# A change to a kernel

A Trainium2 kernel in Tile for eight cores. Each change is traced through the code before it is run; then its result is given, and at the end why.

## The inputs

From the reference program:

~~~python
D_MODEL = 1024
BATCH = 1
SEQ = 2048
DEPTH = 1
CHUNK = 64
MIX_WIDTH = D_MODEL
ATTN_WIDTH = MIX_WIDTH // 2
SGU_WIDTH = MIX_WIDTH - ATTN_WIDTH
HEAD_DIM = 64
N_HEADS = ATTN_WIDTH // HEAD_DIM
KV_HEADS = 2
GQA_GROUP = N_HEADS // KV_HEADS
WINDOW = 128
WINDOW_CHUNKS = WINDOW // CHUNK
ROPE_THETA = 10000.0
SGU_BLOCK = 128
SGU_GROUPS = 4
SGU_GROUP_DIM = SGU_WIDTH // SGU_GROUPS
Q_DIM = N_HEADS * HEAD_DIM
KV_DIM = KV_HEADS * HEAD_DIM
IN_DIM = Q_DIM + 2 * KV_DIM + 2 * SGU_WIDTH
D_FF = int(math.ceil((8 * D_MODEL / 3) / 256) * 256)
NORM_EPS = 1e-6
NEG_INF = -1e30
kernel_name = "hymba_swa_sink_gmlp_sandwich_block"
_drawn_inputs = setup_float32
def setup_float32(seed: int = 0) -> dict:
    key = jax.random.key(0)
    ks = jax.random.split(key, 18)
    f32 = jnp.float32
    def gain(k, n):
        return 1.0 + 0.05 * jax.random.normal(k, (DEPTH, n), f32)
    return {
        "x": jax.random.normal(ks[0], (BATCH, SEQ, D_MODEL), f32),
        "norm_mix_pre": gain(ks[1], D_MODEL),
        "norm_mix_post": gain(ks[2], D_MODEL),
        "w_in": jax.random.normal(ks[3], (DEPTH, D_MODEL, IN_DIM), f32) * D_MODEL ** -0.5,
        "attn_sinks": 0.5 * jax.random.normal(ks[4], (DEPTH, N_HEADS), f32),
        "sgu_ln_g": gain(ks[5], SGU_WIDTH),
        "sgu_ln_b": 0.02 * jax.random.normal(ks[6], (DEPTH, SGU_WIDTH), f32),
        "sgu_w": jax.random.normal(ks[7], (DEPTH, SGU_GROUPS, SGU_BLOCK, SGU_BLOCK), f32) * SGU_BLOCK ** -0.5,
        "sgu_b": 1.0 + 0.1 * jax.random.normal(ks[8], (DEPTH, SGU_GROUPS, SGU_BLOCK), f32),
        "norm_out_attn": gain(ks[9], ATTN_WIDTH),
        "norm_out_sgu": gain(ks[10], SGU_WIDTH),
        "w_out": jax.random.normal(ks[11], (DEPTH, MIX_WIDTH, D_MODEL), f32) * MIX_WIDTH ** -0.5,
        "norm_ffn_pre": gain(ks[12], D_MODEL),
        "norm_ffn_post": gain(ks[13], D_MODEL),
        "w_gate": jax.random.normal(ks[14], (DEPTH, D_MODEL, D_FF), f32) * D_MODEL ** -0.5,
        "w_up": jax.random.normal(ks[15], (DEPTH, D_MODEL, D_FF), f32) * D_MODEL ** -0.5,
        "w_down": jax.random.normal(ks[16], (DEPTH, D_FF, D_MODEL), f32) * D_FF ** -0.5,
    }
def setup_float32(seed=0):
    import zlib
    import numpy as np
    out = dict(_drawn_inputs(seed))
    spreads = {}
    factors = {'attn_sinks': 8.0, 'sgu_ln_g': 3.015, 'sgu_ln_b': 7.019}
    for name, (base, spread) in spreads.items():
        noise = np.random.default_rng([zlib.crc32(name.encode()), seed]).standard_normal(out[name].shape)
        drawn = base * np.exp(spread * noise) if base else spread * noise
        out[name] = __import__('jax').numpy.asarray(drawn.astype(out[name].dtype))
    for name, factor in factors.items():
        out[name] = (out[name] * factor).astype(out[name].dtype)
    return out
def setup_inputs():
    return {k: jnp.asarray(v).astype(jnp.bfloat16) for k, v in setup_float32(0).items()}
~~~

## The kernel

This version passes the check below. Lines that stand in the diff are not repeated here, as marked.

~~~python
# ... lines 1 to 18 stand in the diff
    pos = np.maximum(np.arange(-64, 2048), 0).astype(np.float32)
# ... lines 20 to 56 stand in the diff
            nc.sync.dma_start(xx[:], x[bass.ds(pid * 256 + t * 128, 128), :])
            xt.append(xx)
        xh = ap_.tile([64, D], BF, name="xh", tag="xh", bufs=1)
        nc.sync.dma_start(xh[:], x[bass.ds((pid * 256 + 1984) % 2048, 64), :])
        cs32 = []
        for t in range(3):
            c_ = cp.tile([128, 97], F32, name=f"cs32_{t}", tag=f"cs32_{t}")
            if t < 2:
                nc.sync.dma_start(c_[:], tbl[bass.ds(pid * 256 + 64 + t * 128, 128), :])
# ... lines 66 to 131 stand in the diff
            c_ = cp.tile([128, 96], BF, name=f"cs{t}", tag=f"cs{t}")
            nc.gpsimd.tensor_copy(c_[0:n], cs32[t][0:n, 0:96])
# ... lines 134 to 170 stand in the diff
        hk = ap_.tile([64, 128], BF, name="hk", bufs=1)
        nc.vector.tensor_tensor(hk[:], hm1[:], hm2[:], ALU.add)
        php = tp()
# ... lines 174 to 227 stand in the diff
                pT.append(pt_)
# ... lines 229 to 235 stand in the diff
                                         Vw[2 * t + c][:, g, :], start=True, stop=True)
                den = sm.tile([128, 4], F32, name="den", bufs=4)
                nc.vector.tensor_tensor(den[:].unsqueeze(2), pa[:, :, 64:65], es[:, 4 * g:4 * g + 4].unsqueeze(2), ALU.add)
# ... lines 239 to 245 stand in the diff
                nc.tensor.transpose(p[:, k, :], a[:, 128 * k:128 * k + 128], ident[:])
            nc.vector.tensor_tensor(mixT[t][:, 0:4, :], p[:, 0:4, :],
                                    gcol[:, 16:20].unsqueeze(2).to_broadcast([128, 4, 128]), ALU.mult)
        def proj(w, t):
            p = mm()
# ... lines 251 to 281 stand in the diff
                nc.tensor.transpose(p[:, k, :], s[:, 128 * k:128 * k + 128], ident[:])
# ... lines 283 to 335 stand in the diff
        for ch in range(6):
# ... lines 337 to 364 stand in the diff
~~~

## The check

Each version is built for the chip and then run in the instruction-level simulator with its race detector on. The run must end, and the outputs must be finite and agree with the reference within bounds. A version can fail by a data race, a semaphore race, a deadlock, NaN or inf, wrong values, a read of memory that it has not written, or a refusal by the build. The simulator fills memory that was never written with NaN and refuses most reads of bytes that still belong to an earlier tile. Tile gives a tile its slot at its first write; tiles of one tag take their slots in the order in which the code first writes them, while other ready work may be reordered; a deadlock over slots is found when the kernel is built.

## Change 1, to the kernel above

~~~diff
--- before.py
+++ after.py
@@ -1,18 +1,25 @@
+import contextlib
+import ml_dtypes
 import numpy as np
-import ml_dtypes
 import concourse.bass as bass
 import concourse.tile as tile
 from concourse import mybir
+from concourse.libnrt import (
+    PhysicalAddress,
+    get_dma_mask_from_physical,
+    logical_to_physical_core_id,
+)
 BF = mybir.dt.bfloat16
 F32 = mybir.dt.float32
 AF = mybir.ActivationFunctionType
 ALU = mybir.AluOpType
 AX = mybir.AxisListType
 D = 1024
-T = 256
 FF = 2816
 NFF = FF // 128
 EPS = 1e-6
+POOL = mybir.EngineType.Pool
+SP = mybir.EngineType.SP
 def input_shard_spec():
     return {}
 def _tables():
@@ -20,37 +27,46 @@
     inv = (1.0 / (np.float32(10000.0) ** (np.arange(0, 64, 2, dtype=np.float32) / np.float32(64)))).astype(np.float32)
     ang = pos[:, None] * inv[None, :]
     c, s = np.cos(ang), np.sin(ang)
-    rope = np.concatenate([c, -s, s], axis=1)
     mask = np.zeros((2112, 1), np.float32)
     mask[64:128] = -1e30
-    return np.concatenate([rope, mask], axis=1).astype(np.float32)
+    return np.concatenate([c, -s, s, mask], axis=1).astype(np.float32)
 def kernel(tc, ins, outs):
     nc = tc.nc
     out = outs[0]
     x = ins["x"][0]
-    w_in = ins["w_in"][0].rearrange("(k p) n -> p k n", p=128)
-    w_out = ins["w_out"][0].rearrange("(k p) n -> p k n", p=128)
-    w_gate = ins["w_gate"][0].rearrange("(k p) n -> p k n", p=128)
-    w_up = ins["w_up"][0].rearrange("(k p) n -> p k n", p=128)
-    w_down = ins["w_down"][0].rearrange("(k p) n -> p k n", p=128)
+    def kview(name):
+        return ins[name][0].rearrange("(k p) n -> p k n", p=128)
+    w_in, w_out, w_gate, w_up, w_down = map(kview, ("w_in", "w_out", "w_gate", "w_up", "w_down"))
     tbl = nc.inline_tensor(_tables(), name="ropetbl")
-    idt = nc.inline_tensor(np.eye(128, dtype=np.float32), name="identtbl")
+    idt = nc.inline_tensor(np.eye(128).astype(ml_dtypes.bfloat16), name="identtbl")
     pid = nc.sync.partition_id()
-    import contextlib
     with contextlib.ExitStack() as es_:
         cp = es_.enter_context(tc.sbuf_pool(name="const", bufs=1))
         wp = es_.enter_context(tc.sbuf_pool(name="wring", bufs=10))
         ap_ = es_.enter_context(tc.sbuf_pool(name="acts", bufs=2))
         sm = es_.enter_context(tc.sbuf_pool(name="small", bufs=2))
-        mmp = es_.enter_context(tc.psum_pool(name="mm", bufs=6))
+        mmp = es_.enter_context(tc.psum_pool(name="mm", bufs=4))
+        atp = es_.enter_context(tc.psum_pool(name="at", bufs=2))
         tpp = es_.enter_context(tc.psum_pool(name="tp", bufs=2))
         def mm():
             return mmp.tile([128, 512], F32, name="mm", tag="mm")
+        def at():
+            return atp.tile([128, 512], F32, name="at", tag="at")
         def tp():
             return tpp.tile([128, 8, 128], BF, name="tp", tag="tp")
-        wqkv = [cp.tile([128, 768], BF, name=f"wqkv{k}", tag=f"wqkv{k}") for k in range(8)]
+        ident = cp.tile([128, 128], BF, name="ident")
+        nc.scalar.dma_start(ident[:], idt[:, :])
+        prow = cp.tile([28, 128], BF, name="prow")
+        for (nm, lo, n) in (("norm_mix_pre", 0, 8), ("norm_ffn_pre", 8, 8), ("norm_out_attn", 16, 4),
+                            ("norm_out_sgu", 20, 4)):
+            nc.gpsimd.dma_start(prow[lo:lo + n, :], ins[nm][0].rearrange("(r c) -> r c", c=128))
+        nc.gpsimd.dma_start(prow[24:28, :], ins["sgu_b"][0])
+        sinkb = cp.tile([128, 8], BF, name="sinkb")
+        nc.gpsimd.dma_start(sinkb[:], ins["attn_sinks"][0:1, :].to_broadcast([128, 8]))
+        wq2 = [wp.tile([128, 4096], BF, name="w", tag="w") for _ in range(2)]
+        wqkv = [wq2[k // 4][:, 768 * (k % 4):768 * (k % 4) + 768] for k in range(8)]
         for k in range(8):
-            nc.scalar.dma_start(wqkv[k][:], w_in[:, k, 0:768])
+            nc.scalar.dma_start(wqkv[k], w_in[:, k, 0:768])
         xt = []
         for t in range(2):
             xx = ap_.tile([128, D], BF, name=f"x{t}", tag=f"x{t}", bufs=1)
@@ -66,66 +82,68 @@
             else:
                 nc.sync.dma_start(c_[0:64], tbl[bass.ds(pid * 256, 64), :])
             cs32.append(c_)
-        id32 = cp.tile([128, 128], F32, name="id32")
-        nc.gpsimd.dma_start(id32[:], idt[:, :])
-        ident = cp.tile([128, 128], BF, name="ident")
-        nc.vector.tensor_copy(ident[:], id32[:])
-        prow = cp.tile([28, 128], BF, name="prow")
-        for (nm, lo, n) in (("norm_mix_pre", 0, 8), ("norm_ffn_pre", 8, 8), ("norm_out_attn", 16, 4),
-                            ("norm_out_sgu", 20, 4)):
-            nc.gpsimd.dma_start(prow[lo:lo + n, :], ins[nm][0].rearrange("(r c) -> r c", c=128))
-        nc.gpsimd.dma_start(prow[24:28, :], ins["sgu_b"][0])
-        sw = cp.tile([128, 4, 128], BF, name="sw")
-        nc.gpsimd.dma_start(sw[:], ins["sgu_w"][0].rearrange("g i j -> i g j"))
-        sinkb = cp.tile([128, 8], BF, name="sinkb")
-        nc.gpsimd.dma_start(sinkb[:], ins["attn_sinks"][0:1, :].to_broadcast([128, 8]))
-        lng = cp.tile([128, 512], BF, name="lng")
-        nc.gpsimd.dma_start(lng[:], ins["sgu_ln_g"][0:1, :].to_broadcast([128, 512]))
-        lnb = cp.tile([128, 512], BF, name="lnb")
-        nc.gpsimd.dma_start(lnb[:], ins["sgu_ln_b"][0:1, :].to_broadcast([128, 512]))
-        gpm = cp.tile([128, D], BF, name="gpm")
-        nc.gpsimd.dma_start(gpm[:], ins["norm_mix_post"][0:1, :].to_broadcast([128, D]))
-        gpf = cp.tile([128, D], BF, name="gpf")
-        nc.gpsimd.dma_start(gpf[:], ins["norm_ffn_post"][0:1, :].to_broadcast([128, D]))
-        def wtile(name, a, b, n):
-            return wp.tile([128, a, n], BF, name=name, tag="w", padded_shape=None) if False else wp.tile([128, 4096], BF, name=name, tag="w")
         def wload(src, k0, k1, c0, c1):
             w = wp.tile([128, 4096], BF, name="w", tag="w")
             n = c1 - c0
             v = w[:, 0:(k1 - k0) * n].rearrange("p (k n) -> p k n", n=n)
             nc.sync.dma_start(v, src[:, k0:k1, c0:c1])
             return v
+        def bload(name, n):
+            t_ = cp.tile([128, n], BF, name=name + "_b")
+            nc.sync.dma_start(t_[:], ins[name][0:1, :].to_broadcast([128, n]))
+            return t_
         wv = wload(w_in, 0, 8, 1280, 1792)
+        sw = cp.tile([128, 4, 128], BF, name="sw")
+        nc.sync.dma_start(sw[:], ins["sgu_w"][0].rearrange("g i j -> i g j"))
+        lng = bload("sgu_ln_g", 512)
+        lnb = bload("sgu_ln_b", 512)
         wu = wload(w_in, 0, 8, 768, 1280)
-        wo = [wload(w_out, 4 * i, 4 * i + 4, 0, 1024) for i in range(2)]
+        wo = [wload(w_out, 0, 4, 0, 1024)]
+        gpm = bload("norm_mix_post", D)
+        wo.append(wload(w_out, 4, 8, 0, 1024))
         mhalf = cp.tile([128, 1], F32, name="mhalf")
-        nc.gpsimd.memset(mhalf[:], -0.5)
+        nc.vector.memset(mhalf[:], -0.5)
         dummy = cp.tile([128, 1], F32, name="dummy")
         nc.scalar.activation(dummy[:], mhalf[:], AF.Exp)
-        def rstd_from(ssq, n, np_=128):
+        wz = cp.tile([128, 512], BF, name="wz")
+        nc.vector.memset(wz[:], 0.0)
+        for i in range(9):
+            pz = at()
+            nc.tensor.matmul(pz[:], wz[:, 0:128], wz[:], start=True, stop=True)
+        ones64 = cp.tile([64, 64], BF, name="ones64")
+        nc.gpsimd.memset(ones64[:], 1.0)
+        def rstd_from(a, b=None, np_=128):
             ms = sm.tile([128, 1], F32, name="ms", tag="ms", bufs=8)
-            nc.gpsimd.tensor_scalar(ms[0:np_], ssq, 1.0 / n, EPS, ALU.mult, ALU.add)
+            if b is None:
+                nc.gpsimd.tensor_scalar(ms[0:np_], a, EPS, None, ALU.add)
+            else:
+                nc.gpsimd.tensor_scalar(ms[0:np_], a, b, EPS, ALU.add, ALU.add)
             r = sm.tile([128, 1], F32, name="rstd", tag="rstd", bufs=12)
             nc.gpsimd.tensor_tensor(r[0:np_], ms[0:np_], mhalf[0:np_], ALU.pow)
             return r
-        def sumsq(in_, np_=128, n=D):
-            junk = sm.tile([128, D], BF, name="junk", tag="junk", bufs=2)
+        def meansq(in_, n, np_=128, total=None):
+            junk = sm.tile([128, D], BF, name="junk", tag="junk", bufs=1)
             s = sm.tile([128, 1], F32, name="ssq", tag="ssq", bufs=8)
-            nc.scalar.activation(junk[0:np_, 0:n], in_, AF.Square, accum_out=s[0:np_])
+            nc.scalar.activation(junk[0:np_, 0:n], in_, AF.Square, scale=float((total or n) ** -0.5), accum_out=s[0:np_])
             return s
         pgt = tp()
         nc.tensor.transpose(pgt[:, 0, 0:28], prow[:], ident[0:28, 0:28])
         gcol = cp.tile([128, 28], F32, name="gcol")
         nc.vector.tensor_copy(gcol[:], pgt[:, 0, 0:28])
         xT = cp.tile([128, 8, 320], BF, name="xT")
-        for t, (src, off, n) in enumerate(((xt[0], 64, 128), (xt[1], 192, 128), (xh, 0, 64))):
+        def xtrans(src, off, n, split):
             p = tp()
             for k in range(8):
                 nc.tensor.transpose(p[:, k, 0:n], src[0:n, k * 128:(k + 1) * 128], ident[0:n, 0:n])
-            nc.vector.tensor_tensor(xT[:, :, off:off + n], p[:, :, 0:n],
-                                    gcol[:, 0:8].unsqueeze(2).to_broadcast([128, 8, n]), ALU.mult)
-        rs = [rstd_from(sumsq(xt[0][:])[:], D), rstd_from(sumsq(xt[1][:])[:], D),
-              rstd_from(sumsq(xh[:], 64)[0:64], D, 64)]
+            for (a, b) in split:
+                nc.vector.tensor_tensor(xT[:, a:b, off:off + n], p[:, a:b, 0:n],
+                                        gcol[:, a:b].unsqueeze(2).to_broadcast([128, b - a, n]), ALU.mult)
+        xtrans(xt[0], 64, 128, ((0, 4), (4, 8)))
+        xtrans(xh, 0, 64, ((0, 8),))
+        xtrans(xt[1], 192, 128, ((0, 4), (4, 8)))
+        rs = [rstd_from(meansq(xt[0][:], D)[:]), None, None]
+        rs[2] = rstd_from(meansq(xh[:], D, 64)[0:64], None, 64)
+        rs[1] = rstd_from(meansq(xt[1][:], D)[:])
         cs = []
         for t in range(3):
             n = 128 if t < 2 else 64
@@ -134,37 +152,62 @@
             cs.append(c_)
         sink8 = cp.tile([128, 8], F32, name="sink8")
         nc.gpsimd.tensor_scalar(sink8[:], sinkb[:], 8.0, None, ALU.mult)
-        swp = tp()
-        for g in range(4):
-            nc.tensor.transpose(swp[:, g, :], sw[:, g, :], ident[:])
-        swT = cp.tile([128, 4, 128], BF, name="swT")
-        nc.scalar.copy(swT[:], swp[:, 0:4, :])
-        nc.gpsimd.memset(swT[64:128, :, 0:64], 0.0)
-        pq = [mm() for _ in range(2)]
-        pkv = [mm() for _ in range(3)]
+        mkb = cp.tile([64, 128], BF, name="mkb")
+        nc.gpsimd.memset(mkb[:], 0.0)
+        nc.gpsimd.tensor_scalar(mkb[:, 0:64], mkb[:, 0:64], cs32[0][0:64, 96:97], None, ALU.add)
+        pkv2 = mm()
+        pq, pkv = [None, None], [pkv2[:, 0:256], pkv2[:, 256:512]]
+        def qkv(t):
+            pq[t] = mm()
+            for k in range(8):
+                lhs = xT[:, k, 64 + 128 * t:192 + 128 * t]
+                nc.tensor.matmul(pkv[t], lhs, wqkv[k][:, 512:768], start=k == 0, stop=k == 7)
+                nc.tensor.matmul(pq[t][:], lhs, wqkv[k][:, 0:512], start=k == 0, stop=k == 7)
+        qkv(0)
+        pkh = mm()
         for k in range(8):
-            st, sp = k == 0, k == 7
-            for t in range(2):
-                lhs = xT[:, k, 64 + 128 * t:192 + 128 * t]
-                nc.tensor.matmul(pq[t][:], lhs, wqkv[k][:, 0:512], start=st, stop=sp)
-                nc.tensor.matmul(pkv[t][:, 0:256], lhs, wqkv[k][:, 512:768], start=st, stop=sp)
-            nc.tensor.matmul(pkv[2][0:64, 0:256], xT[:, k, 0:64], wqkv[k][:, 512:768], start=st, stop=sp)
+            nc.tensor.matmul(pkh[0:64, 0:256], xT[:, k, 0:64], wqkv[k][:, 512:768], start=k == 0, stop=k == 7)
         kT = cp.tile([128, 320], BF, name="kT")
         Vw = [cp.tile([128, 2, 65], BF, name=f"Vw{i}", tag=f"Vw{i}") for i in range(4)]
         for i in range(4):
             nc.gpsimd.memset(Vw[i][:, :, 64:65], 1.0)
-        qT = []
+        qT = [None, None]
         def rope(src, c, n, nh, m1, m2):
             cosb = c[0:n, 0:32].unsqueeze(1).to_broadcast([n, 2 * nh, 32])
             nsin = c[0:n, 32:64].unsqueeze(1).to_broadcast([n, nh, 32])
             psin = c[0:n, 64:96].unsqueeze(1).to_broadcast([n, nh, 32])
             s4 = src.rearrange("p (h a d) -> p h a d", a=2, d=32)
             m4 = m2.rearrange("p (h a d) -> p h a d", a=2, d=32)
-            nc.vector.tensor_tensor(m1.rearrange("p (h d) -> p h d", d=32), src.rearrange("p (h d) -> p h d", d=32), cosb, ALU.mult)
             nc.vector.tensor_tensor(m4[:, :, 0, :], s4[:, :, 1, :], nsin, ALU.mult)
             nc.vector.tensor_tensor(m4[:, :, 1, :], s4[:, :, 0, :], psin, ALU.mult)
+            nc.vector.tensor_tensor(m1.rearrange("p (h d) -> p h d", d=32), src.rearrange("p (h d) -> p h d", d=32), cosb, ALU.mult)
+        def rope_tile(t):
+            qn = ap_.tile([128, 640], BF, name="qn")
+            nc.scalar.activation(qn[:, 512:640], pkv[t][:, 0:128], AF.Copy, scale=rs[t][:])
+            nc.scalar.activation(qn[:, 0:512], pq[t][:], AF.Copy, scale=rs[t][:])
+            nc.scalar.activation(Vw[2 * t + 1][:, :, 0:64], pkv[t][:, 128:256].rearrange("p (g d) -> p g d", d=64),
+                                 AF.Copy, scale=rs[t][:])
+            nc.gpsimd.tensor_copy(Vw[2 * t][64:128, :, 0:64], Vw[2 * t + 1][0:64, :, 0:64])
+            if t == 0:
+                nc.gpsimd.tensor_copy(Vw[2][0:64, :, 0:64], Vw[1][64:128, :, 0:64])
+            m1 = ap_.tile([128, 640], BF, name="m1")
+            m2 = ap_.tile([128, 640], BF, name="m2")
+            rope(qn[:], cs[t], 128, 10, m1[:], m2[:])
+            qr = ap_.tile([128, 5, 2, 64], BF, name="qr")
+            nc.vector.tensor_tensor(qr[:, 4].rearrange("p g d -> p (g d)"), m1[:, 512:640], m2[:, 512:640], ALU.add)
+            nc.vector.tensor_tensor(qr[:, 0:4].rearrange("p j g d -> p g j d"),
+                                    m1[:, 0:512].rearrange("p (g j d) -> p g j d", g=2, d=64),
+                                    m2[:, 0:512].rearrange("p (g j d) -> p g j d", g=2, d=64), ALU.add)
+            p = tp()
+            for j in (4, 0, 1, 2, 3):
+                nc.tensor.transpose(p[:, j, :], qr[:, j].rearrange("p g d -> p (g d)"), ident[:])
+            q_ = ap_.tile([128, 4, 128], BF, name="qT")
+            nc.vector.tensor_copy(kT[:, 64 + 128 * t:192 + 128 * t], p[:, 4, :])
+            nc.scalar.copy(q_[:], p[:, 0:4, :])
+            qT[t] = q_
+        rope_tile(0)
         hn = ap_.tile([64, 256], BF, name="hn", bufs=1)
-        nc.scalar.activation(hn[:], pkv[2][0:64, 0:256], AF.Copy, scale=rs[2][0:64])
+        nc.scalar.activation(hn[:], pkh[0:64, 0:256], AF.Copy, scale=rs[2][0:64])
         hm1 = ap_.tile([64, 128], BF, name="hm1", bufs=1)
         hm2 = ap_.tile([64, 128], BF, name="hm2", bufs=1)
         rope(hn[:, 0:128], cs[2], 64, 2, hm1[:], hm2[:])
@@ -174,54 +217,32 @@
         nc.tensor.transpose(php[:, 0, 0:64], hk[:], ident[0:64, 0:64])
         nc.vector.tensor_copy(kT[:, 0:64], php[:, 0, 0:64])
         nc.gpsimd.tensor_copy(Vw[0][0:64, :, 0:64], hn[:, 128:256].rearrange("p (g d) -> p g d", d=64))
-        for t in range(2):
-            qn = ap_.tile([128, 640], BF, name="qn")
-            nc.scalar.activation(qn[:, 0:512], pq[t][:], AF.Copy, scale=rs[t][:])
-            nc.scalar.activation(qn[:, 512:640], pkv[t][:, 0:128], AF.Copy, scale=rs[t][:])
-            nc.scalar.activation(Vw[2 * t + 1][:, :, 0:64], pkv[t][:, 128:256].rearrange("p (g d) -> p g d", d=64),
-                                 AF.Copy, scale=rs[t][:])
-            nc.gpsimd.tensor_copy(Vw[2 * t][64:128, :, 0:64], Vw[2 * t + 1][0:64, :, 0:64])
-            if t == 0:
-                nc.gpsimd.tensor_copy(Vw[2][0:64, :, 0:64], Vw[1][64:128, :, 0:64])
-            m1 = ap_.tile([128, 640], BF, name="m1")
-            m2 = ap_.tile([128, 640], BF, name="m2")
-            rope(qn[:], cs[t], 128, 10, m1[:], m2[:])
-            qr = ap_.tile([128, 5, 2, 64], BF, name="qr")
-            nc.vector.tensor_tensor(qr[:, 0:4].rearrange("p j g d -> p g j d"),
-                                    m1[:, 0:512].rearrange("p (g j d) -> p g j d", g=2, d=64),
-                                    m2[:, 0:512].rearrange("p (g j d) -> p g j d", g=2, d=64), ALU.add)
-            nc.vector.tensor_tensor(qr[:, 4].rearrange("p g d -> p (g d)"), m1[:, 512:640], m2[:, 512:640], ALU.add)
-            p = tp()
-            for j in range(5):
-                nc.tensor.transpose(p[:, j, :], qr[:, j].rearrange("p g d -> p (g d)"), ident[:])
-            q_ = ap_.tile([128, 4, 128], BF, name="qT")
-            nc.scalar.copy(q_[:], p[:, 0:4, :])
-            nc.vector.tensor_copy(kT[:, 64 + 128 * t:192 + 128 * t], p[:, 4, :])
-            qT.append(q_)
+        qkv(1)
         mixT = [ap_.tile([128, 8, 128], BF, name="mixT") for _ in range(2)]
         def attention(t):
             es = sm.tile([128, 8], F32, name="es")
             pT = []
             ptp = tp()
             for g in range(2):
-                ps = mm()[:].rearrange("p (j k) -> p j k", j=4)
+                ps = at()[:].rearrange("p (j k) -> p j k", j=4)
                 for j in range(4):
                     for c in range(2):
+                        masked = t == 0 and c == 0
+                        if masked:
+                            nc.tensor.matmul(ps[0:64, j, :], ones64[:], mkb[:], start=True, stop=False)
                         nc.tensor.matmul(ps[64 * c:64 * c + 64, j, :],
                                          qT[t][64 * g:64 * g + 64, j, 64 * c:64 * c + 64],
                                          kT[64 * g:64 * g + 64, 128 * t + 64 * c:128 * t + 64 * c + 128],
-                                         start=True, stop=True)
-                if t == 0:
-                    nc.vector.tensor_scalar(ps[0:64, :, 0:64], ps[0:64, :, 0:64], cs32[0][0:64, 96:97], None, ALU.add)
+                                         start=not masked, stop=True)
                 mx = sm.tile([128, 4], F32, name="mx", bufs=4)
                 nc.vector.tensor_reduce(mx[:], ps, AX.X, ALU.max)
                 nc.vector.tensor_tensor(mx[:], mx[:], sink8[:, 4 * g:4 * g + 4], ALU.max)
+                nb = sm.tile([128, 4], F32, name="nb", bufs=4)
+                nc.vector.tensor_scalar(nb[:], mx[:], -0.125, None, ALU.mult)
                 nc.vector.tensor_tensor(es[:, 4 * g:4 * g + 4], sink8[:, 4 * g:4 * g + 4], mx[:], ALU.subtract)
-                sd = ap_.tile([128, 4, 128], F32, name="sd")
-                nc.vector.tensor_tensor(sd[:], ps, mx[:].unsqueeze(2).to_broadcast([128, 4, 128]), ALU.subtract)
                 pb = ap_.tile([128, 4, 128], BF, name="pb")
-                nc.scalar.activation(pb[:], sd[:], AF.Exp, scale=0.125)
                 for j in range(4):
+                    nc.scalar.activation(pb[:, j, :], ps[:, j, :], AF.Exp, scale=0.125, bias=nb[:, j:j + 1])
                     nc.tensor.transpose(ptp[:, 4 * g + j, :], pb[:, j, :], ident[:])
                 pt_ = ap_.tile([128, 4, 128], BF, name="pT")
                 nc.vector.tensor_copy(pt_[:], ptp[:, 4 * g:4 * g + 4, :])
@@ -229,7 +250,7 @@
             nc.scalar.activation(es[:], es[:], AF.Exp, scale=0.125)
             a = ap_.tile([128, 512], BF, name="a")
             for g in range(2):
-                pa = mm()[:, 0:260].rearrange("p (j d) -> p j d", d=65)
+                pa = at()[:, 0:260].rearrange("p (j d) -> p j d", d=65)
                 for j in range(4):
                     for c in range(2):
                         nc.tensor.matmul(pa[64 * c:64 * c + 64, j, :], pT[g][:, j, 64 * c:64 * c + 64],
@@ -239,7 +260,7 @@
                 nc.vector.reciprocal(den[:], den[:])
                 nc.vector.tensor_tensor(a[:, 256 * g:256 * g + 256].rearrange("p (j d) -> p j d", d=64), pa[:, :, 0:64],
                                         den[:].unsqueeze(2).to_broadcast([128, 4, 64]), ALU.mult)
-            r = rstd_from(sumsq(a[:], n=512)[:], 512)
+            r = rstd_from(meansq(a[:], 512)[:])
             nc.vector.tensor_scalar(a[:], a[:], r[:], None, ALU.mult)
             p = tp()
             for k in range(4):
@@ -251,31 +272,29 @@
             for k in range(8):
                 nc.tensor.matmul(p[:], xT[:, k, 64 + 128 * t:192 + 128 * t], w[:, k, :], start=k == 0, stop=k == 7)
             return p
-        def sgu_v(t):
-            p = proj(wv, t)
+        def sgu_v(t, p):
             gv = ap_.tile([128, 512], BF, name="gv")
             nc.scalar.activation(gv[:], p[:], AF.Gelu, scale=rs[t][:])
             st = sm.tile([128, 6], F32, name="bst")
             nc.vector.bn_stats(st[:], gv[:])
             mv = sm.tile([128, 2], F32, name="mv")
             nc.vector.bn_aggr(mv[:], st[:])
-            r = rstd_from(mv[:, 1:2], 1)
+            r = rstd_from(mv[:, 1:2])
             nc.vector.tensor_scalar(gv[:], gv[:], mv[:, 0:1], r[:], ALU.subtract, ALU.mult)
             nc.vector.tensor_tensor(gv[:], gv[:], lng[:], ALU.mult)
             nc.vector.tensor_tensor(gv[:], gv[:], lnb[:], ALU.add)
             return gv
-        def sgu_u(t, gv):
-            p = proj(wu, t)
+        def sgu_u(t, p, gv):
             gu = ap_.tile([128, 512], BF, name="gu")
             nc.scalar.activation(gu[:], p[:], AF.Gelu, scale=rs[t][:])
-            pg = mm()
+            pg = at()
             for g in range(4):
                 nc.tensor.matmul(pg[:, 128 * g:128 * g + 128], swT[:, g, :], gv[:, 128 * g:128 * g + 128], start=True, stop=True)
             s = ap_.tile([128, 512], BF, name="s")
             for g in range(4):
                 sl = slice(128 * g, 128 * g + 128)
                 nc.vector.scalar_tensor_tensor(s[:, sl], pg[:, sl], gcol[:, 24 + g:25 + g], gu[:, sl], ALU.add, ALU.mult)
-            r = rstd_from(sumsq(s[:], n=512)[:], 512)
+            r = rstd_from(meansq(s[:], 512)[:])
             nc.vector.tensor_scalar(s[:], s[:], r[:], None, ALU.mult)
             p = tp()
             for k in range(4):
@@ -283,53 +302,65 @@
             nc.vector.tensor_tensor(mixT[t][:, 4:8, :], p[:, 0:4, :],
                                     gcol[:, 20:24].unsqueeze(2).to_broadcast([128, 4, 128]), ALU.mult)
         attention(0)
+        rope_tile(1)
+        pv = [proj(wv, 0), proj(wv, 1)]
         attention(1)
-        gv0 = sgu_v(0)
-        gv1 = sgu_v(1)
-        sgu_u(0, gv0)
-        sgu_u(1, gv1)
+        swp = tp()
+        for g in range(4):
+            nc.tensor.transpose(swp[:, g, :], sw[:, g, :], ident[:])
+        swT = cp.tile([128, 4, 128], BF, name="swT")
+        nc.vector.tensor_copy(swT[:], swp[:, 0:4, :])
+        nc.gpsimd.memset(swT[64:128, :, 0:64], 0.0)
+        gv = [sgu_v(0, pv[0]), sgu_v(1, pv[1])]
+        pu = [proj(wu, 0), proj(wu, 1)]
+        sgu_u(0, pu[0], gv[0])
+        sgu_u(1, pu[1], gv[1])
         hT = cp.tile([128, 8, 256], BF, name="hT")
         x2 = []
-        def post(pm, gain, res, dst):
-            ss = []
-            for n in range(2):
-                ss.append(sumsq(pm[n][:], n=512))
-            tot = sm.tile([128, 1], F32, name="tot")
-            nc.gpsimd.tensor_tensor(tot[:], ss[0][:], ss[1][:], ALU.add)
-            r = rstd_from(tot[:], D)
-            for n in range(2):
-                sl = slice(512 * n, 512 * n + 512)
-                tmp = ap_.tile([128, 512], F32, name="ptmp")
-                nc.vector.scalar_tensor_tensor(tmp[:], pm[n][:], r[:], gain[:, sl], ALU.mult, ALU.mult)
-                nc.vector.tensor_tensor(dst[:, sl], tmp[:], res[:, sl], ALU.add)
+        def post_stats(pm, n, gain):
+            s = meansq(pm[:], 512, total=D)
+            y = ap_.tile([128, 512], F32, name="y", bufs=3)
+            nc.vector.tensor_tensor(y[:], pm[:], gain[:, 512 * n:512 * n + 512], ALU.mult)
+            return s, y
+        def post_apply(y, r, res, dst, n):
+            sl = slice(512 * n, 512 * n + 512)
+            nc.vector.scalar_tensor_tensor(dst[:, sl], y[:], r[:], res[:, sl], ALU.mult, ALU.add)
         def outproj(t):
             pm = [mm(), mm()]
-            for k in range(8):
+            for (k0, k1) in ((0, 4), (4, 8)):
                 for n in range(2):
-                    nc.tensor.matmul(pm[n][:], mixT[t][:, k, :], wo[k // 4][:, k % 4, 512 * n:512 * n + 512],
-                                     start=k == 0, stop=k == 7)
+                    for k in range(k0, k1):
+                        nc.tensor.matmul(pm[n][:], mixT[t][:, k, :], wo[k // 4][:, k % 4, 512 * n:512 * n + 512],
+                                         start=k == 0, stop=k == 7)
+            sy = [post_stats(pm[n], n, gpm) for n in range(2)]
+            r = rstd_from(sy[0][0][:], sy[1][0][:])
             xx = ap_.tile([128, D], F32, name="x2")
-            post(pm, gpm, xt[t], xx)
+            for n in range(2):
+                post_apply(sy[n][1], r, xt[t], xx, n)
             x2.append(xx)
-            r = rstd_from(sumsq(xx[:])[:], D)
+            sq = [meansq(xx[:, 512 * n:512 * n + 512], 512, total=D) for n in range(2)]
+            r = rstd_from(sq[0][:], sq[1][:])
             h = ap_.tile([128, D], BF, name="h")
-            nc.vector.tensor_scalar(h[:], xx[:], r[:], None, ALU.mult)
             p = tp()
-            for k in range(8):
-                nc.tensor.transpose(p[:, k, :], h[:, 128 * k:128 * k + 128], ident[:])
-            nc.vector.tensor_tensor(hT[:, :, 128 * t:128 * t + 128], p[:],
-                                    gcol[:, 8:16].unsqueeze(2).to_broadcast([128, 8, 128]), ALU.mult)
+            for n in range(2):
+                nc.vector.tensor_scalar(h[:, 512 * n:512 * n + 512], xx[:, 512 * n:512 * n + 512], r[:], None, ALU.mult)
+                for k in range(4 * n, 4 * n + 4):
+                    nc.tensor.transpose(p[:, k, :], h[:, 128 * k:128 * k + 128], ident[:])
+                nc.vector.tensor_tensor(hT[:, 4 * n:4 * n + 4, 128 * t:128 * t + 128], p[:, 4 * n:4 * n + 4, :],
+                                        gcol[:, 8 + 4 * n:12 + 4 * n].unsqueeze(2).to_broadcast([128, 4, 128]), ALU.mult)
         outproj(0)
         outproj(1)
         hff = cp.tile([128, NFF, 256], BF, name="hff")
+        flip = [0]
         def ffn(j, wg, wu_, jj, lo, hi):
-            p = mm()
+            flip[0] += 1
+            p = mm() if flip[0] % 3 else at()
             n = hi - lo
             pg, pu = p[:, 0:n], p[:, 256:256 + n]
             for (pp, w) in ((pg, wg), (pu, wu_)):
                 for k in range(8):
                     nc.tensor.matmul(pp, w[:, k, 128 * jj:128 * jj + 128], hT[:, k, lo:hi], start=k == 0, stop=k == 7)
-            s = ap_.tile([128, 256], BF, name="silu", bufs=4)
+            s = ap_.tile([128, 256], BF, name="silu", bufs=3)
             nc.scalar.activation(s[:, 0:n], pg, AF.Silu)
             nc.vector.tensor_tensor(hff[:, j, lo:hi], pu, s[:, 0:n], ALU.mult)
         wd = []
@@ -337,28 +368,47 @@
             c0, c1 = 512 * ch, min(FF, 512 * ch + 512)
             wg = wload(w_gate, 0, 8, c0, c1)
             wu_ = wload(w_up, 0, 8, c0, c1)
+            if ch == 0:
+                gpf = bload("norm_ffn_post", D)
             nj = (c1 - c0) // 128
-            if ch == 0:
-                for (lo, hi) in ((0, 128), (128, 256)):
-                    for jj in range(nj):
-                        ffn(4 * ch + jj, wg, wu_, jj, lo, hi)
-            else:
+            for (lo, hi) in (((0, 128), (128, 256)) if ch == 0 else ((0, 256),)):
                 for jj in range(nj):
-                    ffn(4 * ch + jj, wg, wu_, jj, 0, 256)
+                    ffn(4 * ch + jj, wg, wu_, jj, lo, hi)
         for i in range(6):
             wd.append(wload(w_down, 4 * i, min(NFF, 4 * i + 4), 0, 1024))
-        ov = out[0].rearrange("(r t p) f -> t p r f", t=2, p=128)
-        for t in range(2):
-            pd = [mm(), mm()]
-            for j in range(NFF):
+        rx = cp.tile([128, 4, 7, 512], BF, name="rx")
+        ov = out[0].rearrange("(r t p) (n f) -> t n p r f", t=2, p=128, n=2)
+        with tc.collective(replica_groups=[list(range(8))], shared_outs=[rx[:]], sems=4) as cc:
+            def ship(o, t, halves):
+                for arm in tc.SwitchCoreId([POOL, SP], n=512):
+                    node = arm.logical - arm.logical % 8
+                    rank = arm.logical % 8
+                    odd = arm.node_id_4
+                    phys = [logical_to_physical_core_id(node % 128 + i, odd, trn_type="TRN2") for i in range(8)]
+                    for n in halves:
+                        sl = slice(512 * n, 512 * n + 512)
+                        if rank:
+                            pa = PhysicalAddress.from_phys(phys[0])
+                            cc.remote_dma(rx[:, 2 * t + n, rank - 1, :], o[:, sl], remote_sem=cc.sems[2 * t + n],
+                                          pid=pa.pnc, routing_id=arm.pa.rid,
+                                          dma_engine_mask=get_dma_mask_from_physical(arm.pa.phys, phys[0]))
+                        else:
+                            if t == 0 and n == 0:
+                                cc.wait_entry_barrier(synchronizes=[rx[:]])
+                            inc = sum(bin(get_dma_mask_from_physical(phys[i], phys[0])).count("1") for i in range(1, 8))
+                            cc.wait_inc(cc.sems[2 * t + n], inc, acquire=[rx[:, 2 * t + n]])
+                            nc.sync.dma_start(ov[t, n][:, 0, :], o[:, sl])
+                            nc.sync.dma_start(ov[t, n][:, 1:8, :], rx[:, 2 * t + n])
+            for t in range(2):
+                sy = []
                 for n in range(2):
-                    nc.tensor.matmul(pd[n][:], hff[:, j, 128 * t:128 * t + 128], wd[j // 4][:, j % 4, 512 * n:512 * n + 512],
-                                     start=j == 0, stop=j == NFF - 1)
-            o = ap_.tile([128, D], BF, name="o")
-            post(pd, gpf, x2[t], o)
-            every = cp.tile([128, 8, D], BF, name="every", tag="every")
-            with tc.collective(replica_groups=[list(range(8))], shared_outs=[every[:]], sems=1) as cc:
-                (recv,) = cc.sems
-                inc = cc.remote_dma_broadcast_einops(every[:], o[:], remote_sem=recv, repeat="R p f -> S p R f")
-                cc.wait_inc(recv, inc, acquire=[every[:]])
-            nc.sync.dma_start(ov[t], every[:])
+                    pd = mm()
+                    for j in range(NFF):
+                        nc.tensor.matmul(pd[:], hff[:, j, 128 * t:128 * t + 128], wd[j // 4][:, j % 4, 512 * n:512 * n + 512],
+                                         start=j == 0, stop=j == NFF - 1)
+                    sy.append(post_stats(pd, n, gpf))
+                r = rstd_from(sy[0][0][:], sy[1][0][:])
+                o = ap_.tile([128, D], BF, name="o")
+                for n in range(2):
+                    post_apply(sy[n][1], r, x2[t], o, n)
+                ship(o, t, (0, 1))
~~~

### Trace

1. Hunks in order.
 - Imports and helpers: `T` is dropped. The bf16 identity table replaces the fp32 one, so `id32` goes.
 - PSUM pools: `mm` shrinks from 6 to 4 and `at` is new with 2, beside `tp` with 2.
 - QKV weights move from eight const tiles into two `w` ring tiles.
 - Loads are regrouped, `bload` is added, nine warm-up matmuls write `at`, and `ones64` is new.
 - `rstd_from` and `meansq` are rescaled. `xtrans` is split and reordered.
 - `mkb` is new. `pkv2` puts two key/value results in one bank.
 - Rope is split into `rope_tile`. Attention masks by a matmul, and exp reads `ps` with a bias.
 - SGU projections are hoisted and `swT` is built later.
 - Outproj and down-projection use `post_stats`/`post_apply`.
 - The broadcast becomes a gather into `rx` on rank 0.

2. PSUM space. Each `mm` and `at` tile is 512 fp32, 2048 bytes. Each `tp` tile is 8·128·2 = 2048 bytes. 4 + 2 + 2 = 8 banks, exactly the eight available.

3. SBUF space, as a difference.
 - Const loses `wqkv` 12288, `id32` 512 and `every` 16384. It gains `rx` 4·7·512·2 = 28672, `wz` 1024, `mkb` 256 and `ones64` 128. That is +896.
 - Acts lose `sd` 4096, `ptmp` 4096 and one silu buffer 512, and gain `y` 6144: −2560.
 - Small loses one junk buffer of 2048 bytes and gains only tiny tiles.
 - The footprint falls, so space is not the fault.

4. Ring `w`, ten slots. First writes run wq2 (2), wv, wu, wo0, wo1, which is six. Chunk 0 makes eight, chunk 1 ten, and chunk 2 takes the wq2 slots, released by `qkv(1)`, and so on. `wqkv[k]` spans columns 768·(k%4) up to 3072. Columns 3072 to 4095 are never read. No cycle appears here.

5. `mm` with four slots.
 - First writes: pkv2, pq0, pkh, pq1. Then pv0 and pv1 need two releases.
 - pq0 ends in `rope_tile(0)` and pkh in `hn`, both without needing pv. pkv2 and pq1 end in `rope_tile(1)`, written before the projections.
 - pu0 and pu1 then take the remaining two while pv is held.
 - Outproj holds two per t, and ffn and `pd` free theirs at once.
 - `at` is held at most two at a time. `y` with three buffers needs the fourth write to wait for the first `post_apply`, whose inputs are already made.
 No waiting cycle is found.

6. Do the `pkv2` halves clobber each other? `qkv(0)` ends k = 7 before `qkv(1)` issues its start. The start clears bits of the bank, not data, so `pkv[0]` stays readable. The page on PSUM says exactly this. ACT reading `pkv[0]` beside PE writing `pkv[1]` is one tensor and one bank, which Tile serializes between two engines.

7. Norms. `scale=float((total or n) ** -0.5)` under Square makes the accumulated sum the mean. Two halves with total 1024 add to the mean through `ALU.add, ALU.add` with EPS. For layer norm the variance plus EPS is unchanged. The halo call uses `np_=64`, with `a` sliced to 64 rows. Values agree.

8. The mask value. Table rows 64 to 127 hold −1e30 in column 96. For pid 0, `cs32[0]` partitions 0–63 are those rows, and for other pids column 96 is zero. `mkb[:, 0:64]` therefore holds −1e30 in all 64 rows on core 0, and `ones64` sums them to −6.4e31, finite in fp32. Columns 64–127 get 0. Max, `nb = -0.125*mx` and exp give 0 on masked keys. The arithmetic is right.

9. The mask's accumulation flags. At t = 0, c = 0, each j: mask with `start=True, stop=False`, then the score with start False. The bits over columns of j are set by the first, so the second adds. For c = 1 the output is on partitions 64–127, other quadrants. Flags are in order.

10. Which array rows do these two matmuls use?
 - The mask has `ones64[:]` and `mkb[:]`, both on partitions 0–63: K = 64, row tile 0.
 - For g = 0 the score reads `qT[t][0:64, ...]` and `kT[0:64, ...]`, the same row tile.
 - For g = 1 it reads `qT[t][64:128, ...]` and `kT[64:128, ...]`: row tile 64.
 - Both write `ps[0:64, j, :]`, the same bank, quadrants 0 and 1, the same 128 fp32 columns.
 Does anything order them beyond issue? The Trainium skill's PSUM page says different row tiles may not access one bank at the same time and that software must keep them apart. It measures error 1004 from four fp32 columns up in one bank × quadrant. Its TensorE page says matmuls on different row groups run concurrently, about 4 ns apart.

11. Is there a wait between them? Both are on `nc.tensor`, consecutive in the loop, with no other engine's instruction between. For two TensorE instructions Tile gives queue order only, which is named as not enough across row tiles. The pair recurs for g = 1, j = 0, 1, 2, 3. After the score of j, the c = 1 score is also row tile 64, then the next mask returns to row tile 0 in the same bank, so the alternation repeats. The old version masked with a VectorE add after the scores, and every matmul into one `ps` tile used row 64·g. This hazard is new. In-order completion of matmuls does not stop overlapping streams of 128 columns. The suspicion stands.

12. Remaining tensor-engine reads. `pa` uses K = 128 throughout. `swT` is written before `sgu_u` reads it, and its lower-left block is zeroed by the later memset. `wz` is set before the warm-up matmuls, whose results nobody reads.

13. `bload` passes distinct names without a tag. `mixT` is allocated in a comprehension with only a name, so a tag from the name is plausible; lng, lnb, gpm and gpf then keep separate slots. The printed code does not settle this fully.

14. The gather. Rank r sends `o[:, sl]` to `rx[:, 2t+n, r-1]`, ranks 1–7 filling seven slots. Rank 0 waits on `cc.sems[2t+n]` for the summed mask counts, then stores slots 1:8. Four semaphores serve four pieces, one each, so counts cannot mix. Rank 0 waits for the entry barrier once, at t = 0, n = 0. Senders print no barrier wait of their own; whether `remote_dma` contains it is not shown. Only rank 0 writes `out`; which core's output is compared is not shown either.

15. Weighing. Slots, space, values and the gather's counts close on printed lines or lean on unseen builder behaviour. The one documented breach is step 10: for g = 1 at t = 0, a row-tile-0 mask and a row-tile-64 score write one bank × quadrant back to back with only queue order. The forecast is a PSUM bank conflict, less than certain because the detector must model overlap of row tiles.

Verdict before the run: it fails with a data race (chance of passing: 42 in 100).

### Result

The version failed with a data race.

~~~text
concourse.bass_interp.WorkerRaceCondition: Worker process crashed during simulation: 1 (exit code 1), 2 (exit code 1), 3 (exit code 1), 4 (exit code 1), 5 (exit code 1), 6 (exit code 1), 7 (exit code 1), 8 (exit code 1)
Worker 1 raised bass_rust.PsumBankConflict: PSUM bank conflict (core 0): PE WRITE(at_383) and the earlier PE WRITE(at_383) both use PSUM bank 4, partitions 0-31, and nothing orders them: the earlier instruction is PE instruction #198 and engine PE is only synchronized with PE instructions through #166. PSUM collision: two Tensor Engine matmuls from different row tiles (stationary operands at SBUF partitions 64 and 0, tiling mode 64x64) write the same PSUM bank quadrant (partitions 0-63 and 0-63) without ordering. The PE array runs different row tiles of one tiling mode concurrently; on trn2 th [cut]
Prior Instruction I-385 :  PE Matmult out=[dt.float32@at_383_set:[[512, 64], [1, 128]]] in=[dt.bfloat16@kT_287_set+20480:[[320, 64], [1, 128]], dt.bfloat16@qT_316_set+32768:[[512, 64], [1, 64]]] start_tensor_calc=False stop_tensor_calc=True tile_size=(64, 64) tile_position=(64, 0) ldweights=False  layer=timed_kernel
Current Instruction I-387 :  PE Matmult out=[dt.float32@at_383_set+128:[[512, 64], [1, 128]]] in=[dt.bfloat16@mkb_257_set:[[128, 64], [1, 128]], dt.bfloat16@ones64_189_set:[[64, 64], [1, 64]]] start_tensor_calc=True stop_tensor_calc=False tile_size=(64, 64) tile_position=(0, 0) ldweights=False  layer=timed_kernel
Prior Instruction Traceback:
File "kernel.py", line 304, in kernel
attention(0)
File "kernel.py", line 233, in attention
nc.tensor.matmul(ps[64 * c:64 * c + 64, j, :],
~~~

## Trying a fix

Steps 10 and 11 found this fault. The message pairs I-385, the g = 1 score at tile_position (64, 0), with I-387, the next j's mask at (0, 0), both in `at_383`, bank 4. The mask operands must therefore exist on, and be read from, partitions 64 to 127 too.

~~~diff
--- before.py
+++ after.py
@@ -111,5 +111,5 @@
             pz = at()
             nc.tensor.matmul(pz[:], wz[:, 0:128], wz[:], start=True, stop=True)
-        ones64 = cp.tile([64, 64], BF, name="ones64")
+        ones64 = cp.tile([128, 64], BF, name="ones64")
         nc.gpsimd.memset(ones64[:], 1.0)
         def rstd_from(a, b=None, np_=128):
@@ -153,7 +153,8 @@
         sink8 = cp.tile([128, 8], F32, name="sink8")
         nc.gpsimd.tensor_scalar(sink8[:], sinkb[:], 8.0, None, ALU.mult)
-        mkb = cp.tile([64, 128], BF, name="mkb")
-        nc.gpsimd.memset(mkb[:], 0.0)
-        nc.gpsimd.tensor_scalar(mkb[:, 0:64], mkb[:, 0:64], cs32[0][0:64, 96:97], None, ALU.add)
+        mkb = cp.tile([128, 128], BF, name="mkb")
+        nc.gpsimd.memset(mkb[:, 64:128], 0.0)
+        for g in range(2):
+            nc.gpsimd.tensor_copy(mkb[64 * g:64 * g + 64, 0:64], cs32[0][0:64, 96:97].to_broadcast([64, 64]))
         pkv2 = mm()
         pq, pkv = [None, None], [pkv2[:, 0:256], pkv2[:, 256:512]]
@@ -230,5 +231,6 @@
                         masked = t == 0 and c == 0
                         if masked:
-                            nc.tensor.matmul(ps[0:64, j, :], ones64[:], mkb[:], start=True, stop=False)
+                            nc.tensor.matmul(ps[0:64, j, :], ones64[64 * g:64 * g + 64, :],
+                                             mkb[64 * g:64 * g + 64, :], start=True, stop=False)
                         nc.tensor.matmul(ps[64 * c:64 * c + 64, j, :],
                                          qT[t][64 * g:64 * g + 64, j, 64 * c:64 * c + 64],
~~~

Mask and score of one g now share a row tile, so each `ps` bank sees one row tile while its scores are made. Bytes per partition stay the same, and the sum stays 64 times -1e30. The three Pool writes of `mkb` touch disjoint bytes and read nothing that Pool wrote. The shifted copy has the form of the `Vw` copies. The main risk is a fault hidden later, above all in the gather, whose builder behaviour is not printed. Chance of passing: 66 in 100.

The patched version passed the check.

The pass confirms that, with both `mkb` slices read from partitions `64 * g` up, the conflict is gone and no later fault shows, the gather included; the patched version was not run on a chip. The patch cures the fault and gives up no part of the change. "must therefore exist" is too strong: the earlier kernel's VectorE mask add also kept one row tile per `ps`. The patched copy adds nothing to the t = 1 path, which has no mask.

## Why change 1 failed

The rule, on the Trainium skill's PSUM page, is that different row tiles of one tiling mode may not write one bank and quadrant unordered; Tile gives two TensorE writes into one tile queue order only. In the earlier kernel VectorE added the mask, so every matmul into one `ps` used row 64·g. The fault is not the simulator's alone: for trn2 that page measured error 1004 for such writes from four columns up. These have 128.

The trace in hindsight. Steps 10 and 11 decided it. Step 11's "the next mask returns to row tile 0 in the same bank" is the pair that the run reported; the same-j pair that step 10 started from is not in the message.

Step 14 is loose in "Rank 0 waits on `cc.sems[2t+n]`": here `cc.wait_inc` declares the count and itself holds no engine. The store reading `rx[:, 2 * t + n]` waits for it.

Step 13 rested on a guess about default tags. The patched version keeps `bload` and the gather unchanged, which settles those doubts for the simulator only. The space sums of steps 2 and 3 recount correctly.

To carry over. When a change adds a matmul that shares a PSUM tile with others, compare the start partitions of the operands of every matmul writing that bank and quadrant, for each value of the group index; under Tile, queue order alone does not separate different row tiles of one tiling mode.
